# Hybrid layer: chunked delta-rule recurrence and causal latent attention, jointly projected

A Trainium2 kernel in Tile, and a series of changes to it. Each change is traced through the code, then its result is given.

The kernel normalises and modulates x, turns it into split high and low fp32r tiles `hTh` and `hTl`, and forms the `w_in` projections with three matmuls per k in `mm3`. Eight units of four 64-token chunks then run through `prep`, `products`, `invert`, `tmat`, `chain` and `post` in a hand-placed pipeline, while the generator `fill` puts projection matmuls between them. `chain` carries a per-head state through PSUM tag rc and gathers the output in tag ry, with the state and the values stacked by rows in `ST`. Attention follows per head pair and causal block, and a last stage multiplies both branches with the gated `w_out` and adds x. Semaphores, slot reuse and queue order come from the framework, from the tags, `bufs` counts and priorities in the code.

## The inputs

The reference program's inputs, by name, type and shape:

~~~text
x: float32 [1, 1024, 1024]
c: float32 [1, 1024]
positions: int32 [1, 1024]
norm_g: float32 [1, 1024]
w_ada: float32 [1, 1024, 3072]
b_ada: float32 [1, 3072]
w_in: float32 [1, 1024, 3360]
w_vmix_down: float32 [0, 1024, 32]
mu_shift: float32 [1, 1664]
mu_vmix: float32 [0, 32]
w0: float32 [1, 512]
w_decay_up: float32 [1, 64, 512]
a0: float32 [1, 512]
w_iclr_up: float32 [1, 64, 512]
v0: float32 [0, 512]
w_vmix_up: float32 [0, 32, 512]
k_k: float32 [1, 512]
k_a: float32 [1, 512]
r_k: float32 [1, 8, 64]
lnx_w: float32 [1, 512]
lnx_b: float32 [1, 512]
q_norm_g: float32 [1, 384]
kv_norm_g: float32 [1, 256]
w_uq: float32 [1, 384, 768]
w_ukv: float32 [1, 256, 1024]
w_out: float32 [1, 1024, 1024]
final_g: float32 [1024]
~~~

## The kernel

This version passes the check below. Parts that the changes do not touch are left out, as marked.

~~~python
import math
from contextlib import ExitStack, contextmanager
import numpy as np
import concourse.bass as bass
import concourse.tile as tile
from concourse import mybir
from concourse._compat import with_exitstack
F32 = mybir.dt.float32
F32R = mybir.dt.float32r
BF16 = mybir.dt.bfloat16
I32 = mybir.dt.int32
AF = mybir.ActivationFunctionType
ALU = mybir.AluOpType
AX = mybir.AxisListType
PSUM = bass.MemoryType.PSUM
DRAM = bass.MemoryType.DRAM
P = 128
S = 1024
D = 1024
NK = D // P
HALF = 512
H = 8
NP = 4
RW = 512
C = 64
NC_ = S // C
O_LORA = 1536
O_GR = 1664
O_CQ = 2176
O_CKV = 2560
O_KR = 2816
O_GM = 2848
EPS = 1e-6
GN_EPS = 64e-5
KAPPA = math.exp(-0.5)
QUICK = (20, 100)
BKR = 4
BV = 2
CB = {"GA": 10, "rq": 3, "KB": 2, "ST": 2, "N": 1}
AHEAD = 2
PTB = 3
ORDER = tuple((s, i) for s in range(2) for i in range(8))
EARLY = 58
AHS = (58, 59)
QKS = (1, 2, 3, 4, 5, 6, 8, 9, 10, 11, 12)
WRAW = 2
PREP = ((0, 0, 1, 2, 3, 15, 15), (4, 4, 5, 6, 7, 13, 13), (9, 9, 10, 11, 12, 14, 14), (0, 0, 1, 2, 3, 5, 5))
PROD = ((17, 19), (15, 18), (17, 21), (9, 13))
BONUS = (12, 1, 1)
TURN = ((2, 13, 14), (2, 5, 6), (2, 5, 6))
FETCH = (11, 8, 11, 1)
TMAT = ((16, 18), (15, 17), (15, 17), (13, 15))
POST = ((1, 1, 5, 5, 8), (0, 0, 9, 9, 13))
EVAC = 120
QT_ = 256
STEPS = (20, 20, 24, 24, 24, 24, 24, 24, 24, 24, 14)
RATE = (2.3, 2.2, 1.69, 1.69, 1.69, 1.69, 1.69, 1.69, 1.69, 1.69, 1)
SCALE = 96 ** -0.5
_COLS = [("c", 8), ("norm_g", 8), ("b_shift", 8), ("b_scale", 8), ("mu", 13), ("a0", 4), ("k_k", 4),
         ("k_a", 4), ("r_k", 4), ("lnx_w", 8), ("lnx_b", 8), ("q_g", 3), ("kv_g", 2),
         ("inv", 1), ("sgn", 1), ("hs_a", 1), ("hs_b", 1), ("ones", 1), ("pw", 1)]
_COL = {}
for _n, _k in _COLS:
    _COL[_n] = sum(k for _, k in _COLS[: len(_COL)])
NCOL = sum(k for _, k in _COLS)
_CST = [("ident", 128), ("blk", 128), ("cum", 128), ("m_a", 128), ("m_b", 128), ("caus", 128)]
_CS = {}
for _n, _k in _CST:
    _CS[_n] = (sum(k for _, k in _CST[: len(_CS)]), _k)
NCST = sum(k for _, k in _CST)
@with_exitstack
def hymba_kernel(ctx: ExitStack, tc: tile.TileContext, x, pos, cols, cst, winit, w_ada, b_gate, w_in, w_lora, w0,
                 w_uqn, w_uqr, w_k, w_v, w_out, final_g, out, dbg=None):
    nc = tc.nc
    V, A, G, T, SY = nc.vector, nc.scalar, nc.gpsimd, nc.tensor, nc.sync
    def tap(name, ap):
        if dbg is not None and name in dbg:
            SY.dma_start(dbg[name], ap)
    def pool(stack, name, bufs=1, **kw):
        if kw.get("space") is not DRAM:
            kw["reuse_waits"] = "tile"
        return stack.enter_context(tc.tile_pool(name=name, bufs=bufs, **kw))
    const = pool(ctx, "const")
    dram = pool(ctx, "dram", space=DRAM)
    colt = const.tile([P, NCOL], F32, name="colt")
    SY.dma_start(colt[:], cols)
    cstt = const.tile([P, NCST], F32, name="cstt")
    def col(name, i=0):
        return colt[:, _COL[name] + i: _COL[name] + i + 1]
    def cs(name):
        a, n = _CS[name]
        return cstt[:, a: a + n]
    ident = cs("ident")
    identb = const.tile([P, P], BF16, name="identb")
    causb = const.tile([P, P], BF16, name="causb")
    rs = [const.tile([P, 8], F32, name=f"rs{i}") for i in range(2)]
    d_cos = dram.tile([P, S], F32, name="d_cos")
    d_sin = dram.tile([P, S], F32, name="d_sin")
    d_gate = dram.tile([1, D], F32, name="d_gate")
    d_bv = [dram.tile([P, S], F32, name=f"d_bv{p}") for p in range(NP)]
    d_rkv = {(n, p): dram.tile([P, S], F32, name=f"d_{n}{p}") for n in "rkv" for p in range(NP)}
    d_y = [dram.tile([P, S], F32, name=f"d_y{p}") for p in range(NP)]
    d_gr = [dram.tile([P, S], F32, name=f"d_gr{p}") for p in range(NP)]
    d_gm = [dram.tile([P, S], F32, name=f"d_gm{p}") for p in range(NP)]
    d_c = [dram.tile([P, S], F32, name=f"d_c{p}") for p in range(5)]
    d_kr = dram.tile([2, 32, S], F32, name="d_kr")
    d_n = [dram.tile([32, 32, 32], F32, name=f"d_n{i}") for i in range(8)]
    d_w = [dram.tile([32, 32, 32], F32, name=f"d_w{i}") for i in range(8)]
    d_qr = dram.tile([2, H, 32, S], F32, name="d_qr")
# ... lines 110 to 114 left out
    hTh = [hpool.tile([P, S], F32R, name=f"hTh{k}") for k in range(NK)]
    hTl = [hpool.tile([P, S], F32R, name=f"hTl{k}") for k in range(NK)]
    w_in_r = w_in.rearrange("(k p) n -> p k n", p=P)
    def load_w(c0, m, dst=wpool, nb=4, src=wpool, nr=WRAW):
        parts = []
        for q in range(2):
            ks = slice(q * 4, q * 4 + 4)
            raw = src.tile([P, 4, P], F32, tag="wraw", name="wraw", bufs=nr)
            hi = dst.tile([P, 4, P], F32R, tag="whi", name="whi", bufs=nb - 1)
            lo = dst.tile([P, 4, P], F32R, tag="wlo", name="wlo", bufs=nb - 1)
            SY.dma_start(raw[:, :, :m], w_in_r[:, ks, c0:c0 + m])
            A.copy(hi[:, :, :m], raw[:, :, :m])
            G.tensor_tensor(lo[:, :, :m], raw[:, :, :m], hi[:, :, :m].bitcast(F32), ALU.subtract)
            parts.append((hi, lo))
        return parts
    def mm3(ps, m, w, hsl, k, first, last):
        hi, lo = w[k // 4]
        a, b = hTh[k][:, hsl], hTl[k][:, hsl]
        T.matmul(ps[:m], lhsT=hi[:, k % 4, :m], rhs=a, start=first, stop=False)
        T.matmul(ps[:m], lhsT=hi[:, k % 4, :m], rhs=b, start=False, stop=False)
        T.matmul(ps[:m], lhsT=lo[:, k % 4, :m], rhs=a, start=False, stop=last)
# ... lines 136 to 143 left out
    LW = lwp.tile([P, S], F32, name="LW")
    hpi = lwp.tile([P, 1], F32, name="hpi")
    V.memset(hpi[:], math.pi / 2)
    a0h = lwp.tile([P, 4], F32, name="a0h")
    V.tensor_scalar(a0h[:], colt[:, _COL["a0"]:_COL["a0"] + 4], 0.5, None, ALU.mult)
    kah = lwp.tile([P, 4], F32, name="kah")
    V.tensor_scalar(kah[:], colt[:, _COL["k_a"]:_COL["k_a"] + 4], 0.5, None, ALU.mult)
    kam = lwp.tile([P, 4], F32, name="kam")
    V.tensor_scalar(kam[:], kah[:], -1.0, 1.0, ALU.mult, ALU.add)
    omu = lwp.tile([P, 13], F32, name="omu")
# ... lines 154 to 158 left out
    def etile(nm):
        return evp.tile([P, HALF], F32, tag="e2", name=nm, bufs=3)
    def first(f):
        def g(*a):
            with tc.high_priority(offset=EVAC):
                f(*a)
        return g
    def evac_shift(ti, dest):
        carry = []
        @first
        def f(h, ps):
# ... lines 170 to 172 left out
            if h == 0:
                cy = evp.tile([P, 1], F32, tag="cy", name="cy", bufs=4)
# ... lines 175 to 185 left out
        return f
    def evac_gate(dst):
        @first
        def f(h, ps):
            tg = etile("tg")
            A.activation(tg[:], ps[:], AF.Tanh, scale=0.5)
            V.scalar_tensor_tensor(tg[:], tg[:], 1.0, ps[:], ALU.add, ALU.mult)
            SY.dma_start(dst[:, h * HALF:(h + 1) * HALF], tg[:])
        return f
    cc = colt[:, _COL["c"]:_COL["c"] + 8]
    csil = const.tile([P, 8], F32, name="csil")
# ... lines 197 to 200 left out
    GROUP = [(O_LORA, evac_shift(12, None)), (RW, evac_shift(4, ("k", 0))), (RW + P, evac_shift(5, ("k", 1)))]
    with ExitStack() as s0:
        st = pool(s0, "st0")
        xt = [ch.tile([P, D], F32, tag=t, name=f"xt{i}", bufs=CB[t])
              for i, t in enumerate(("rq", "rq", "rq", "KB", "KB", "ST", "ST", "N"))]
        bs1 = st.tile([P, 8], F32, name="bs1")
        V.tensor_scalar(bs1[:], colt[:, _COL["b_scale"]:_COL["b_scale"] + 8], 1.0, None, ALU.add)
        def load_ada(kt):
            parts = []
            for q in range(4):
                t = ch.tile([P, 2, 2, P], F32, tag="GA", name="wa", bufs=CB["GA"])
                for g in range(2):
                    SY.dma_start(t[:, :, g, :], w_ada_r[:, 2 * q:2 * q + 2, g * D + kt * P:g * D + (kt + 1) * P])
                parts += [t[:, 0], t[:, 1]]
            return parts
        def load_x(i):
            SY.dma_start(xt[i][:], x[i * P:(i + 1) * P, :])
            ss = st.tile([P, 1], F32, tag="ss", name="ss", bufs=8)
            A.activation(hTl[i][:], xt[i][:], AF.Square, accum_out=ss[:])
            V.tensor_scalar(ss[:], ss[:], 1.0 / D, EPS, ALU.mult, ALU.add)
            G.tensor_tensor(ss[:], ss[:], col("pw"), ALU.pow)
            V.tensor_scalar(xt[i][:], xt[i][:], ss[:], None, ALU.mult)
        def modulation(kt):
            w = wa.pop(kt)
            ma = st.tile([P, 2, P], F32, tag="ma", name="ma", bufs=2)
            V.tensor_scalar(ma[:], w[0], csil[:, 0:1], None, ALU.mult)
            for e in range(1, 8):
                V.scalar_tensor_tensor(ma[:], w[e], csil[:, e:e + 1], ma[:], ALU.mult, ALU.add)
            mp = psA.tile([P, 2], F32, tag="rp", name="mp")
            for g in range(2):
                T.matmul(mp[:, g:g + 1], lhsT=ma[:, g, :], rhs=col("ones"), start=True, stop=True)
            sc = st.tile([P, 2], F32, tag="sc", name="sc", bufs=3)
            V.tensor_scalar(sc[:, 0:1], mp[:, 0:1], col("b_shift", kt), None, ALU.add)
            V.tensor_scalar(sc[:, 1:2], mp[:, 1:2], bs1[:, kt:kt + 1], col("norm_g", kt), ALU.add, ALU.mult)
            scs[kt] = sc
        def turn_x(kt, h):
            hs = slice(h * HALF, (h + 1) * HALF)
            sc = scs[kt]
            tp = psA.tile([P, HALF], F32, tag="rp", name="tp")
            for j in range(4):
                T.transpose(tp[:, j * P:(j + 1) * P], xt[h * 4 + j][:, kt * P:(kt + 1) * P], ident)
            hf = st.tile([P, HALF], F32, tag="hf", name="hf", bufs=2)
            A.activation(hf[:], tp[:], AF.Identity, scale=sc[:, 1:2], bias=sc[:, 0:1])
            A.copy(hTh[kt][:, hs], hf[:])
            V.tensor_tensor(hTl[kt][:, hs], hf[:], hTh[kt][:, hs].bitcast(F32), ALU.subtract)
# ... lines 246 to 252 left out
        SY.dma_start(cstt[:], cst)
        V.tensor_copy(identb[:], ident)
        V.tensor_copy(causb[:], cs("caus"))
        ws = [load_w(GROUP[0][0], P)]
        ws.append(load_w(GROUP[1][0], P, src=st))
        for i in range(4, 8):
            load_x(i)
        ws.append(load_w(GROUP[2][0], P, st, 3, st))
        acc = [[(psM if m == 0 else psA).tile([P, HALF], F32, tag=t, name=f"acc{m}{h}", bufs=1 if m == 1 else 2)
                for h, t in enumerate(tags)] for m, tags in enumerate((("mm", "mm"), ("rc", "ry"), ("rt", "rt")))]
        seq = [(0, 0), (1, 0), (0, 1), (1, 1)] + [(kt, h) for kt in range(2, NK) for h in range(2)]
        modulation(0)
        turn_x(*seq[0])
        for i, (kt, h) in enumerate(seq):
            if i + 1 < len(seq):
                k2 = seq[i + 1][0]
                if k2 not in scs:
                    modulation(k2)
                    if k2 + 1 < NK:
                        wa[k2 + 1] = load_ada(k2 + 1)
                turn_x(*seq[i + 1])
            for m in range(3):
                mm3(acc[m][h], P, ws[m], slice(h * HALF, (h + 1) * HALF), kt, kt == 0, kt == NK - 1)
        for m in range(3):
            for h in range(2):
# ... lines 278 to 281 left out
    def proj(c0, m, evac):
        def steps(w):
            for h in range(2):
                ps = psM.tile([P, HALF], F32, tag="mm", name="mm")
                for k in range(NK):
                    mm3(ps, m, w, slice(h * HALF, (h + 1) * HALF), k, k == 0, k == NK - 1)
                    if k == NK - 1:
                        evac(h, ps)
                    yield
        return lambda: load_w(c0, m), steps
    def shift_tile(p, nm):
        ti = {"r": 0, "k": 4, "v": 8}[nm] + p
        return proj(ti * P, P, evac_shift(ti, (nm, p)))
    def latent(which, c0, n, base):
        def ev(i):
            def f(h, ps):
# ... lines 298 to 302 left out
                sp = psM.tile([P, 4], F32, tag="mm", name="lps")
# ... lines 304 to 315 left out
    def scale_ckv():
        for h in range(2):
# ... lines 318 to 324 left out
            ps = psM.tile([P, HALF], F32, tag="mm", name="rps")
# ... lines 326 to 357 left out
    def rotate(x, n, hs, dst, tile=None, tabs=None):
        swap = [(i + 16) % 32 for i in range(32)]
        tile = tile or (lambda nm, dt=F32: evp.tile([P, HALF], dt, tag="e2", name=nm, bufs=3))
# ... lines 361 to 377 left out
    def krope():
        def ev(h, ps):
            hs = slice(h * HALF, (h + 1) * HALF)
            kr = etile("kraw")
            A.copy(kr[0:32], ps[0:32])
            rotate(kr, 32, hs, [d_kr[j, :, hs] for j in range(2)])
        return proj(O_KR, 32, ev)
    tm = pool(left, "tm")
    kbp = pool(top, "kbp", side="right")
    TTs = [ch.tile([P, 8, C], F32, name=f"TT{i}") for i in range(2)]
# ... lines 388 to 390 left out
    def t2(nm, shape=(P, 8, C)):
        return tm.tile(list(shape), F32, tag="t2", name=nm, bufs=5)
    def flat(t):
        return t[:].rearrange("p c t -> p (c t)")
    def pairs(un):
        return [(a, 2 * un["g"] + a, slice(a * QT_, (a + 1) * QT_)) for a in range(2)]
    def load_rkv(un, nm):
        t = (vp if nm == "v" else rkvp).tile([P, 2 * QT_], F32, tag="v" if nm == "v" else "kr", name=nm,
                                             bufs=BV if nm == "v" else BKR)
        for a, p, aq in pairs(un):
            assert (nm, p, un["t"] // 2) in stored, (nm, p, un)
            SY.dma_start(t[:, aq], d_rkv[nm, p][:, un["ts"]])
        return t
    def prep(un):
        cp = slice(un["g"] * 2 * P, (un["g"] + 1) * 2 * P)
        k = load_rkv(un, "k")
        wl = tm.tile([P, 2, P], F32, tag="wl", name="wl")
        SY.dma_start(wl[:].rearrange("p a n -> p (a n)"), w_lora[:, cp])
        w0b = tm.tile([P, 2, P], F32, tag="w0b", name="w0b")
# ... lines 410 to 414 left out
        ps = psA.tile([P, 4, P], F32, tag="rp", name="zps")
        aps = psA.tile([P, HALF], F32, tag="rp", name="aps")
# ... lines 417 to 431 left out
        ps = psA.tile([P, HALF], F32, tag="rp", name="nps")
# ... lines 433 to 435 left out
        rn = tm.tile([P, 8], F32, tag="rn", name="rn", bufs=2)
# ... lines 437 to 445 left out
        ps = psA.tile([P, 8, C], F32, tag="rp", name="cps")
        for i in range(4):
            T.matmul(flat(ps)[:, i * P:(i + 1) * P], lhsT=z[:, i, :], rhs=cs("cum"), start=True, stop=True)
        E = tm.tile([P, 8, C + 1], F32, tag="E", name="E")
# ... lines 450 to 453 left out
        eL = ch.tile([P, 8], F32, tag="eL", name="eL", bufs=4)
# ... lines 455 to 457 left out
        ps = psA.tile([P, HALF], F32, tag="rp", name="kps")
# ... lines 459 to 463 left out
        kb = kbp.tile([P, 8, 2, C], F32, tag="kb", name="kb", bufs=2)
        rq = ch.tile([P, 8, 2, C], F32, tag="rq", name="rq", bufs=CB["rq"])
# ... lines 466 to 469 left out
        un["kwr"] = kwr = tm.tile([P, HALF], F32, tag="kwr", name="kwr")
# ... lines 471 to 479 left out
    def bonus(un):
        ps = psA.tile([P, HALF], F32, tag="rp", name="bps")
        T.matmul(ps[:], lhsT=cs("blk"), rhs=un["kwr"][:], start=True, stop=True)
        v = un["v"] = load_rkv(un, "v")
        bv = t2("bv0", (P, HALF))
        V.tensor_tensor(bv[:], ps[:], v[:], ALU.mult)
        for a, p, aq in pairs(un):
            SY.dma_start(d_bv[p][:, un["ts"]], bv[:, aq])
    def products(un, q):
        kb, rq = un["kb"], un["rq"]
        pp = [psA.tile([P, 4, P], F32, tag="rp", name="gps") for _ in range(2)]
        for i in range(4):
            c = q * 4 + i
            for s in range(2):
                rows = slice(s * 64, s * 64 + 64)
                T.matmul(pp[s][:, i, :], lhsT=kb[rows, c, :, :].rearrange("p a t -> p (a t)"),
                         rhs=rq[rows, c, :, :].rearrange("p a t -> p (a t)"), start=True, stop=True)
        dn = d_n[un["n"]][:].rearrange("(s q c b) i j -> s q b i c j", s=2, q=2, b=2)
        for s in range(2):
            mk = cs("m_b" if s else "m_a")
            ga = ch.tile([P, 4, P], F32, tag="GA", name="GA", bufs=CB["GA"])
            un["GA"][s][q] = ga
            V.tensor_tensor(ga[:], pp[s][:], mk[:, None, :].to_broadcast([P, 4, P]), ALU.mult)
            for b in range(2):
                rr = slice(s * 64 + b * 32, s * 64 + b * 32 + 32)
                SY.dma_start(dn[s, q, b], ga[rr, :, b * 32:b * 32 + 32])
    def alloc_b(un):
        un["KB"] = ch.tile([P, 2, 8, C], F32, tag="KB", name="KB", bufs=CB["KB"])
        un["ST"] = ch.tile([P, 8, 2, C], F32, tag="ST", name="ST", bufs=CB["ST"])
    def turn_kb(un):
        ps = [psA.tile([P, 8, C], F32, tag="rt", name="tps") for _ in range(2)]
        for c in range(8):
            for s in range(2):
                rows = slice(s * 64, s * 64 + 64)
                T.transpose(ps[s][:, c, :], un["kb"][rows, c, :, :].rearrange("p a t -> p (a t)"), ident[rows, rows])
        for s in range(2):
            A.activation(un["KB"][:, s], ps[s][:], AF.Copy, scale=col("hs_b" if s else "hs_a"))
    def turn_v(un, q):
        qs = slice(q * 4, q * 4 + 4)
        ps = psA.tile([64, 4, P], F32, tag="rt", name="vps")
        for i in range(4):
            c = q * 4 + i
            T.transpose(ps[:, i, :], un["v"][:, c * C:(c + 1) * C], ident)
        A.copy(un["ST"][64:128, qs, 0, :], ps[:, :, 0:64])
        A.copy(un["ST"][0:64, qs, 1, :], ps[:, :, 64:128])
    def invert(un):
        i = un["n"]
        N = ch.tile([P, 32, 32], F32, tag="N", name="N", bufs=CB["N"])
        for q in range(4):
            SY.dma_start(N[q * 32:(q + 1) * 32], d_n[i][:])
        W = ch.tile([P, 8, 32], F32, tag="W", name="W")
        SY.dma_start(W[:].rearrange("p i t -> p (i t)"), winit)
        tp = ch.tile([P, 128], F32, tag="wtmp", name="wtmp")
        for u in range(31):
            n, m = u // 4 + 1, 31 - u
            t = tp[:, :n * m].rearrange("p (i t) -> p i t", i=n)
            V.tensor_tensor(t, W[:, 0:n, u:u + 1].to_broadcast([P, n, m]),
                            N[:, u:u + 1, u + 1:32].to_broadcast([P, n, m]), ALU.mult)
            V.tensor_tensor(W[:, 0:n, u + 1:32], W[:, 0:n, u + 1:32], t, ALU.subtract)
        d = d_w[i][:].rearrange("n (i q) t -> q n i t", q=4)
        for q in range(4):
            SY.dma_start(d[q], W[q * 32:(q + 1) * 32])
    def fetch(un):
        i = un["n"]
        TT = un["TT"] = TTs[i % 2]
        dw = d_w[i][:].rearrange("(s c b) i j -> s b i c j", s=2, b=2)
        W1 = ch.tile([P, 8, 32], F32, tag="W1", name="W1")
        T1 = un["T1"] = ch.tile([P, 8, 32], F32, tag="T1", name="T1")
        for s in range(2):
            a = s * 64
            SY.dma_start(W1[a:a + 32], dw[s, 0])
            SY.dma_start(TT[a + 32:a + 64, :, 32:64], dw[s, 1])
            SY.dma_start(TT[a:a + 32, :, 0:32], dw[s, 0])
            V.transpose(flat(T1)[a:a + 32], flat(W1)[a:a + 32])
    def tmat(un):
        GA, TT, T1 = un["GA"], un["TT"], un["T1"]
        ps = psA.tile([P, 8, 32], F32, tag="rt", name="y1ps")
        for c in range(8):
            for s in range(2):
                a = s * 64
                T.matmul(ps[a + 32:a + 64, c, :], lhsT=GA[s][c // 4][a:a + 32, c % 4, 32:64], rhs=T1[a:a + 32, c, :],
                         start=True, stop=True)
        Y1 = ch.tile([P, 8, 32], F32, tag="Y1", name="Y1")
        A.mul(Y1[32:64], ps[32:64], -1.0)
        V.tensor_scalar(Y1[96:128], ps[96:128], -1.0, None, ALU.mult)
        yield
        ps = psA.tile([P, 8, 32], F32, tag="rt", name="y2ps")
        for c in range(8):
            for s in range(2):
                a = s * 64
                T.matmul(ps[a:a + 32, c, :], lhsT=Y1[a + 32:a + 64, c, :], rhs=TT[a + 32:a + 64, c, 32:64],
                         start=True, stop=True)
        A.copy(TT[0:32, :, 32:64], ps[0:32])
        V.tensor_copy(TT[64:96, :, 32:64], ps[64:96])
        for q in range(2):
            A.copy(GA[0][q][0:64, :, 0:C], un["rq"][0:64, q * 4:q * 4 + 4, 0, :])
            A.copy(GA[1][q][64:128, :, 0:C], un["rq"][64:128, q * 4:q * 4 + 4, 0, :])
        yield
    @contextmanager
    def quick(un):
        with tc.high_priority(offset=QUICK[un["n"] > 5]):
            yield
    def chain(un, nxt):
        ST, GA, TT, KB, rq, eL = (un[n] for n in ("ST", "GA", "TT", "KB", "rq", "eL"))
        lo, hi = slice(0, 64), slice(64, 128)
        rows = (lo, hi)
        Sv = un.get("S")
        if Sv is None:
            G.memset(ST[0:64, 0:8:4, 0, :], 0.0)
            G.memset(ST[64:128, 0:8:4, 1, :], 0.0)
        ps = psA.tile([P, 3, 2, C], F32, tag="rc", name="rc", bufs=1)
        Y = un["Y"] = psA.tile([P, 8, C], F32, tag="ry", name="Y", bufs=1)
        for i in range(4):
            last = i == 3 and nxt is None
            cc = [a * 4 + i for a in range(2)]
            for a in range(2):
                for s in range(2):
                    T.matmul(ps[rows[s], 0, a, :], lhsT=GA[s][a][:, i, 0:C], rhs=ST[:, cc[a], s, :], start=True, stop=True)
            X = ch.tile([P, 2, C], F32, tag="X", name="X", bufs=2)
            with quick(un):
                A.copy(X[:], ps[:, 0])
            yield
            for a in range(2):
                for s in range(2):
                    T.matmul(ps[rows[s], 1, a, :], lhsT=TT[rows[s], cc[a], :], rhs=X[rows[s], a, :], start=True, stop=True)
            with quick(un):
                A.mul(ST[lo, i:8:4, 0, :], ps[lo, 1], -1.0)
                A.mul(ST[hi, i:8:4, 1, :], ps[hi, 1], -1.0)
            yield
            Sn = None if last else ch.tile([P, 2, C], F32, tag="S", name="S", bufs=2)
            for a in range(0 if last else 2):
                for s in range(2 if Sv else 0):
                    T.matmul(ps[rows[s], 2, a, :], lhsT=ident[rows[s], rows[s]], rhs=Sv[rows[s], a, :],
                             start=True, stop=False)
                for s in range(2):
                    T.matmul(ps[rows[s], 2, a, :], lhsT=KB[:, s, cc[a], :], rhs=ST[:, cc[a], s, :],
                             start=Sv is None, stop=True)
            if not last:
                dst, n = (ST, i + 1) if i < 3 else (nxt["ST"], 0)
                with quick(un):
                    for a in range(2):
                        for s in range(2):
                            A.mul(dst[rows[s], a * 4 + n, s, :], ps[rows[s], 2, a, :], eL[rows[s], cc[a]:cc[a] + 1])
                    for a in range(2):
                        A.mul(Sn[:, a], ps[:, 2, a], eL[:, cc[a]:cc[a] + 1])
            for a in range(2):
                for s in range(2 if Sv else 0):
                    T.matmul(Y[rows[s], cc[a], :], lhsT=rq[rows[s], cc[a], 1, :], rhs=Sv[rows[s], a, :],
                             start=True, stop=False)
                for s in range(2):
                    T.matmul(Y[rows[s], cc[a], :], lhsT=GA[s][a][:, i, C:2 * C], rhs=ST[:, cc[a], s, :],
                             start=Sv is None, stop=True)
            Sv = Sn
            if i == 3 and nxt:
                nxt["S"] = Sv
            yield
    def post(un):
        Y = un["Y"]
        ys = evp.tile([P, 8, C], F32, tag="p2", name="ys", bufs=2)
        A.copy(ys[:], Y[:])
        s1 = evp.tile([P, 8], F32, tag="s1", name="s1")
        V.tensor_reduce(s1[:], ys[:], AX.X, ALU.add)
        V.tensor_scalar(s1[:], s1[:], 1.0 / C, None, ALU.mult)
        G.tensor_tensor(ys[:], ys[:], s1[:, :, None].to_broadcast([P, 8, C]), ALU.subtract)
        yield
        y2 = evp.tile([P, 8, C], F32, tag="p2", name="y2", bufs=2)
        A.activation(y2[:], ys[:], AF.Square)
        s2 = evp.tile([P, 8], F32, tag="s2", name="s2")
        V.tensor_reduce(s2[:], y2[:], AX.X, ALU.add)
        V.tensor_scalar(s2[:], s2[:], 1.0 / C, GN_EPS, ALU.mult, ALU.add)
        G.tensor_tensor(s2[:], s2[:], col("pw").to_broadcast([P, 8]), ALU.pow)
        G.tensor_tensor(ys[:], ys[:], s2[:, :, None].to_broadcast([P, 8, C]), ALU.mult)
        yield
        for q in range(2):
            last = un["n"] == 7
            p = 2 * un["g"] + q
            ps = (psM if last else psA).tile([64, 4, P], F32, tag="mm" if last else "rt", name="ytps")
            for i in range(4):
                T.transpose(ps[:, i, :], ys[:, q * 4 + i, :], ident)
            for s in range(2):
                rows = slice(s * 64, s * 64 + 64)
                A.activation(y2[rows, q * 4:q * 4 + 4, :], ps[:, :, rows], AF.Identity,
                             scale=col("lnx_w", 2 * p + s)[0:64], bias=col("lnx_b", 2 * p + s)[0:64])
            yield
        bv = evp.tile([P, HALF], F32, tag="p2", name="bv", bufs=2)
        for a, p, aq in pairs(un):
            SY.dma_start(bv[:, aq], d_bv[p][:, un["ts"]])
        y2f = y2[:].rearrange("p c t -> p (c t)")
        G.tensor_tensor(y2f, bv[:], y2f, ALU.add)
        gr = evp.tile([P, HALF], F32, tag="p2", name="gr", bufs=2)
        for a, p, aq in pairs(un):
            SY.dma_start(gr[:, aq], d_gr[p][:, un["ts"]])
        V.tensor_tensor(gr[:], y2f, gr[:], ALU.mult)
        for a, p, aq in pairs(un):
            SY.dma_start(d_y[p][:, un["ts"]], gr[:, aq])
        yield
    def gate_r(p):
        return proj(O_GR + p * P, P, evac_gate(d_gr[p]))
    def gate_m(p):
        return proj(O_GM + p * P, P, evac_gate(d_gm[p]))
    st2, st2b = ctx.enter_context(ExitStack()), ExitStack()
    lat = {}
    def split_to(hi, lo, src, hi_eng="act", lo_eng="dve"):
        if hi_eng == "act":
            A.copy(hi, src)
        else:
            G.tensor_scalar(hi, src, 1.0, 1.0, ALU.mult, ALU.mult)
        (V if lo_eng == "dve" else G).tensor_tensor(lo, src, hi.bitcast(F32), ALU.subtract)
    def load_c(n, base, nm):
        cpool[nm] = pool(st2, nm)
        chi, clo = [[cpool[nm].tile([P, S], F32R, tag="c", name=f"{nm}{w}{i}", bufs=2 * n) for i in range(n)] for w in "hl"]
        for h in range(2):
            hs = slice(h * HALF, (h + 1) * HALF)
            for i in range(n):
                t = etile("cr")
                SY.dma_start(t[:], d_c[base + i][:, hs])
                split_to(chi[i][:, hs], clo[i][:, hs], t[:])
        return chi, clo
    def load_up(w, g, n, c0, m, tag, raws, his, bufs=1):
        hi = his.tile([P, n, m], F32R, tag=tag + "h", name=tag + "h", bufs=bufs)
        lo = his.tile([P, n, m], F32R, tag=tag + "l", name=tag + "l", bufs=bufs)
        raw_ = []
        for k in range(n):
            raw_.append(raws(tag + "r")[:, :m])
            SY.dma_start(raw_[k], w[k * P:(k + 1) * P, c0:c0 + m])
        for k in range(n):
            raw = raw_[k]
            G.tensor_scalar(raw, raw, col(g, k), 1.0, ALU.mult, ALU.mult)
            split_to(hi[:, k], lo[:, k], raw)
        return hi, lo
    def up(ps, n, w, c0, m, ct, hs):
        hi, lo = w
        chi, clo = ct
        for k in range(n):
            T.matmul(ps, lhsT=hi[:, k, c0:c0 + m], rhs=chi[k][:, hs], start=k == 0, stop=False)
            T.matmul(ps, lhsT=hi[:, k, c0:c0 + m], rhs=clo[k][:, hs], start=False, stop=False)
            T.matmul(ps, lhsT=lo[:, k, c0:c0 + m], rhs=chi[k][:, hs], start=False, stop=k == n - 1)
            if k < n - 1:
                yield
    def load_qk(hp, raws=etile):
        return (load_up(w_k, "kv_g", 2, hp * P, P, "wk", raws, b1), load_up(w_uqn, "q_g", 3, hp * P, P, "wq", raws, b1))
    def heads_qk(hp, w, bank):
        wk, wq = w
        for n, w, ct, dst in ((2, wk, lat["ckv"], KT), (3, wq, lat["cq"], QT)):
            for h in range(2):
                hs = slice(h * HALF, (h + 1) * HALF)
                ps = bank()
                yield from up(ps[:], n, w, 0, P, ct, hs)
                for s in range(2):
                    rows = slice(s * 64, s * 64 + 64)
                    t = dst[hp % 2]
                    A.copy(t[0:64, s, 0, hs], ps[rows])
                    V.tensor_tensor(t[0:64, s, 1, hs], ps[rows], t[0:64, s, 0, hs].bitcast(F32), ALU.subtract)
                yield
        for s in range(2):
            G.dma_start(QT[hp % 2][64:96, s], d_qr[:, 2 * hp + s].rearrange("j r t -> r j t"))
    KT, QT = [], []
    def qk_tiles(pool, b):
        KT.append(pool.tile([96, 2, 2, S], F32R, name=f"kt{b}"))
        QT.append(pool.tile([96, 2, 2, S], F32R, name=f"qt{b}"))
        for s in range(2):
            G.dma_start(KT[b][64:96, s], d_kr[:].rearrange("j r t -> r j t"))
    def latents():
        nonlocal b1
        left.close()
        b1 = pool(st2, "b1")
        lat["cq"] = load_c(3, 0, "cq")
        lat["wr"] = [load_up(w_uqr, "q_g", 3, 0, P, "wq", etile, b1)]
        yield
        top.close()
        lat["ckv"] = load_c(2, 3, "ckv")
        yield
    def values():
        nonlocal Vt
        right.close()
        Vt = pool(st2, "vt").tile([P, 8, NP, 2, 2, C], F32R, name="Vt")
        ckv = lat["ckv"]
        with ExitStack() as s2:
            b2 = pool(s2, "b2v")
            def raws(nm):
                return b2.tile([P, HALF], F32, tag="raw", name=nm, bufs=4)
            def qrope(i, h):
                hs = slice(h * HALF, (h + 1) * HALF)
                ps = psM.tile([P, HALF], F32, tag="mm", name="qrps")
                yield from up(ps[:], 3, lat["wr"][i], 0, P, lat["cq"], hs)
                q1 = b2.tile([P, HALF], F32, tag="q1", name="q1", bufs=2)
                A.copy(q1[:], ps[:])
                rotate(q1, P, hs, [d_qr[j, 4 * i:4 * i + 4, :, hs].rearrange("h r t -> (h r) t") for j in range(2)],
                       lambda nm, dt=F32: b2.tile([P, HALF], dt, tag=nm, name=nm, bufs=2), tabs)
                yield
# ... lines 770 to 772 left out
            for d in (d_cos, d_sin):
                tabs.append(b2.tile([P, S], F32, name="tabs", tag="tabs", bufs=2))
                SY.dma_start(tabs[-1][:], d[:])
            yield from qrope(0, 0)
            for i in range(8):
                ps = psM.tile([P, HALF], F32, tag="mm", name="vps")
# ... lines 779 to 794 left out
        yield from heads_qk(0, w, lambda: psM.tile([P, HALF], F32, tag="mm", name="qkps"))
    cpool, Vt, b1 = {}, None, None
    units = [dict(n=i, g=i // 4, t=i % 4, ts=slice(i % 4 * QT_, (i % 4 + 1) * QT_)) for i in range(8)]
    def gate_row():
        for q in range(4):
            qs = slice(q * 256, (q + 1) * 256)
            gs = wpool.tile([1, 256], F32, tag="gs", name="gs")
            SY.dma_start(gs[:], b_gate[:, qs])
            ag = wpool.tile([P, 256], F32, tag="ag", name="ag")
            for e in range(8):
                wg = wpool.tile([P, 256], F32, tag="wg", name="wg", bufs=2)
# ... lines 806 to 813 left out
            gp = psM.tile([1, 256], F32, tag="mm", name="gp")
# ... lines 815 to 823 left out
    def filler():
        ws = [tiles[0][0]()]
        gr, tb = gate_row(), tables()
        for i, (_, steps) in enumerate(tiles):
            if i + 1 < len(tiles):
                ws.append(tiles[i + 1][0]())
            if i >= 6:
                next(tb, None)
                next(tb, None)
            if i == 16:
                yield from scale_ckv()
            if i >= 3:
                next(gr, None)
            yield from steps(ws[i])
        while not turned:
            yield
        yield from values()
    def late(n):
        return min(n, 2) + (n == 7)
    def after(n):
        at_ = {}
        def put(j, f):
            at_.setdefault(j, []).append(f)
# ... lines 847 to 872 left out
    turned, la = [], latents()
    fill = filler()
    debt = 0.0
    for n in range(11):
        at_ = after(n)
        rec = chain(units[n - 2], units[n - 1] if n not in (5, 9) else None) if 2 <= n < 10 else None
        for j in range(STEPS[n]):
            if rec is not None and j % 2 == 0:
                next(rec, None)
            for f in at_.pop(j, ()):
# ... lines 883 to 911 left out
    rss = b1.tile([P, 8], F32, name="rss")
    V.tensor_scalar(rss[:], rs[0][:], SCALE, None, ALU.mult)
    rsn = b1.tile([P, 8], F32, name="rsn")
    V.tensor_scalar(rsn[:], rs[0][:], -SCALE, None, ALU.mult)
    PTs, probs, tail, ocs, od = {}, {}, [], {}, {}
    def scores(hp, s, i):
# ... lines 918 to 921 left out
        sp = psB.tile([P, S], F32, tag="s", name="sp", bufs=2)
# ... lines 923 to 931 left out
    def softmax_a(i, sp):
        n = (i + 1) * P
        mx = at.tile([P, 1], F32, tag="mx", name="mx", bufs=4)
        V.reduce_max(mx[:], sp[:, 0:n], axis=AX.X)
        V.tensor_scalar(mx[:], mx[:], rsn[:, i:i + 1], None, ALU.mult)
        return mx
    def softmax_b(i, sp, mx):
        n = (i + 1) * P
        pr = at.tile([P, S], F32, tag="pr", name="pr", bufs=3)
        sm = at.tile([P, 1], F32, tag="sm", name="sm", bufs=4)
        A.activation(pr[:, 0:n], sp[:, 0:n], AF.Exp, scale=rss[:, i:i + 1], bias=mx[:], accum_out=sm[:])
        V.reciprocal(sm[:], sm[:])
        for a in range(0, n, HALF):
            e = min(n, a + HALF)
            G.tensor_scalar(pr[:, a:e], pr[:, a:e], sm[:], 1.0, ALU.mult, ALU.mult)
        return pr
    def turn_pe(hp, s, i, j0, pr):
        m = min(4, i + 1 - j0)
        tp = psB.tile([P, 4, P], F32, tag="tp", name="tp", bufs=2)
        for j in range(m):
            T.transpose(tp[:, j, :], pr[:, (j0 + j) * P:(j0 + j + 1) * P], ident)
        return tp
    def turn_evac(hp, s, i, j0, tp):
        m = min(4, i + 1 - j0)
        g, b = i // 2, i % 2
        th, tl = PTs[hp, s, g][j0 // 4]
        bs = slice(b * P, (b + 1) * P)
        A.copy(th[:, 0:m, bs], tp[:, 0:m])
        V.tensor_tensor(tl[:, 0:m, bs], tp[:, 0:m], th[:, 0:m, bs].bitcast(F32), ALU.subtract)
    def mix(hp, s, g):
        nj = 2 * g + 2
        PT = PTs.pop((hp, s, g))
        op = ops[:, g % 2]
        for j in range(nj):
            a = P if j == nj - 1 else 0
            th, tl = PT[j // 4]
            lw = Vt[:, j, hp, s, :, :].rearrange("p a d -> p (a d)")
            T.matmul(op[:, a:256], lhsT=lw, rhs=th[:, j % 4, a:256], start=j == 0, stop=False)
            T.matmul(op[:, a:256], lhsT=lw, rhs=tl[:, j % 4, a:256], start=False, stop=j == nj - 1)
        return op
    def gate(hp, s, g, op):
# ... lines 973 to 976 left out
        if hp not in ocs:
            ocs[hp] = at.tile([P, S], F32, tag="oc", name="oc", bufs=1)
        oc = ocs[hp][:, gs]
        if s == 0:
            od[g] = at.tile([P, 256], F32, tag="od", name="od", bufs=4)
# ... lines 982 to 985 left out
    ops = psQ.tile([P, 2, 256], F32, name="op")
    seq = [(hp, s, i) for hp in range(NP) for s, i in ORDER]
    N = len(seq)
    wo, yh, yl = {}, {}, {}
    def load_wo(n, k, hi, lo, pool_=None, gb=None):
        ns = slice(n * HALF, (n + 1) * HALF)
        if gb is None:
            raw, g = etile("wor"), etile("gb")[:]
            SY.dma_start(g, d_gate[:, ns].to_broadcast([P, HALF]))
        else:
            raw, g = pool_.tile([P, HALF], F32, tag="wor", name="wor", bufs=2), gb[:, ns]
        SY.dma_start(raw[:], w_out[k * P:(k + 1) * P, ns])
        G.tensor_tensor(raw[:], raw[:], g, ALU.mult)
        split_to(hi, lo, raw[:])
        wo[n, k] = (hi, lo)
    def omm(ps, n, k, i, first, last):
        ts_ = slice(i * P, (i + 1) * P)
        hi, lo = wo[n, k]
        T.matmul(ps, lhsT=yh[k][:, ts_], rhs=hi, start=first, stop=False)
        T.matmul(ps, lhsT=yh[k][:, ts_], rhs=lo, start=False, stop=False)
        T.matmul(ps, lhsT=yl[k][:, ts_], rhs=hi, start=False, stop=last)
    def ctile(nm, name):
        return cpool[nm].tile([P, S], F32R, tag="c", name=name, bufs=6 if nm == "cq" else 4)
    def split_y(k):
        for h in range(2):
            hs = slice(h * HALF, (h + 1) * HALF)
            if k < 6:
                yr = etile("yr")
                SY.dma_start(yr[:], (d_y[k] if k < 4 else d_gm[k - 4])[:, hs])
                yr = yr[:]
            else:
                yr = yg[k - 4][:, hs]
            split_to(yh[k][:, hs], yl[k][:, hs], yr)
            yield
    def ahead():
        for k in range(4):
            if k < 2:
                t = ctile("cq", f"wo{k}")
                load_wo(0, k, t[:, 0:HALF], t[:, HALF:S])
                yield
            yh[k], yl[k] = (ctile("cq" if k > 1 else "ckv", f"y{w}{k}") for w in "hl")
            if k < 2:
                yield from split_y(k)
    fill, wqk, qk = None, {}, None
    wqk[1] = load_qk(1)
    with tc.high_priority(offset=0):
        for t in range(-AHEAD, N + 2):
            sp = mx = op = None
            if 0 <= t + AHEAD < N:
                hp, s, i = seq[t + AHEAD]
                if (t + AHEAD) % 16 == 0:
                    yg[hp] = yp_pool.tile([P, S], F32, name=f"yg{hp}", tag="yg", bufs=2)
                    SY.dma_start(yg[hp][:], d_gm[hp][:])
                    if qk is not None:
                        for _ in qk:
                            pass
                    qk = None
                sp = scores(hp, s, i)
            if sp is not None:
                hp, s, i = seq[t + AHEAD]
                mx = softmax_a(i, sp)
            if 0 <= t < N:
                hp, s, i = seq[t]
                if (hp, s, i // 2) not in PTs:
                    PTs[hp, s, i // 2] = [[at.tile([P, 4, 256], F32R, tag=f"PT{w}", name=f"PT{w}", bufs=PTB) for w in "hl"]
# ... lines 1051 to 1064 left out
            if t >= 0:
                k, r = divmod(t, 16)
                if r == 0 and k + 1 < NP:
                    qk = heads_qk(k + 1, wqk.pop(k + 1), lambda: psQ.tile([P, HALF], F32, tag="qk", name="qkps"))
# ... lines 1069 to 1081 left out
    for p in range(NP):
        tap(f"yg{p}", (yg[p] if p > 1 else d_gm[p])[:])
    o1a = pool(ctx, "o1a")
    o1 = pool(ctx, "o1b", side="right")
    psC = pool(ctx, "psC", 8, space=PSUM)
    late = ExitStack()
    for ins in tail:
        late.enter_context(tc.issue_after(ins))
    gb = o1.tile([P, D], F32, name="gb")
    SY.dma_start(gb[:], d_gate[:].to_broadcast([P, D]))
    for n in range(2):
        for k in range(2 - 2 * n, 8):
            if n == 0:
                if k >= 4:
                    yh[k], yl[k] = (o1.tile([P, S], F32R, name=f"y{w}{k}") for w in "hl")
                for _ in split_y(k):
                    pass
            if n == 1 and k < 2:
                t = ctile("cq", f"wo{k}")
                t = t[:, 0:HALF], t[:, HALF:S]
            else:
                t = (o1 if (n, k) in ((1, 6), (1, 7)) else o1a).tile([P, 2, HALF], F32R, tag="wo", name="wo",
                                                                    bufs=2 if (n, k) in ((1, 6), (1, 7)) else 8)
                t = t[:, 0], t[:, 1]
            load_wo(n, k, *t, o1, gb)
    late.close()
    fg = o1.tile([P, D], F32, name="fg")
    SY.dma_start(fg[:], final_g.to_broadcast([P, D]))
    G.tensor_scalar(fg[:], fg[:], math.sqrt(D), 1.0, ALU.mult, ALU.mult)
    pso = [psC.tile([P, HALF], F32, tag="po", name="po") for _ in range(8)]
    for k in range(8):
        for i in range(8):
            omm(pso[i][:], 0, k, i, k == 0, k == 7)
    xo, s0 = [], o1.tile([P, 8], F32, name="s0")
    def square(xr, acc):
        jk = evp.tile([P, HALF], F32, tag="p2", name="jk", bufs=2)
        A.activation(jk[:], xr[:], AF.Square, accum_out=acc)
    for i in range(8):
        xr = o1.tile([P, HALF], F32, name=f"xo{i}")
        SY.dma_start(xr[:], x[i * P:(i + 1) * P, 0:HALF])
        xo.append(xr)
        with tc.high_priority(offset=400):
            V.tensor_tensor(xr[:], xr[:], pso[i][:], ALU.add)
        square(xr, s0[:, i:i + 1])
    for i in range(8):
        ps = psC.tile([P, HALF], F32, tag="po", name="po")
        for k in range(8):
            omm(ps[:], 1, k, i, k == 0, k == 7)
        xr = o1.tile([P, HALF], F32, tag="xr1", name="xr1", bufs=2)
        SY.dma_start(xr[:], x[i * P:(i + 1) * P, HALF:D])
        V.tensor_tensor(xr[:], xr[:], ps[:], ALU.add)
        ss = o1.tile([P, 1], F32, tag="oss", name="oss", bufs=2)
        square(xr, ss[:])
        V.tensor_scalar(ss[:], ss[:], s0[:, i:i + 1], D * EPS, ALU.add, ALU.add)
        G.tensor_tensor(ss[:], ss[:], col("pw"), ALU.pow)
        for n, t in enumerate((xo[i], xr)):
            ns = slice(n * HALF, (n + 1) * HALF)
            V.scalar_tensor_tensor(t[:], t[:], ss[:], fg[:, ns], ALU.mult, ALU.mult)
            SY.dma_start(out[i * P:(i + 1) * P, ns], t[:])
def _layout(inputs):
    f = {k: np.asarray(v) for k, v in inputs.items()}
    def c(v):
        return np.ascontiguousarray(v)
    def colpack(v):
        return v.reshape(-1, P).T
    def two(v):
        return np.repeat(v.reshape(H, 1, 64), 2, axis=1).reshape(-1)
# ... lines 1149 to 1156 left out
    parts["inv"] = np.tile(inv.astype(np.float32), 8)
    parts["sgn"] = np.tile(np.repeat(np.array([-1.0, 1.0], np.float32), 16), 4)
# ... lines 1159 to 1188 left out
def kernel(**inputs):
    import concourse.bacc as _bacc
    from concourse.bass_utils import run_bass_kernel_spmd as _run
    arrays = _layout(inputs)
    nc = _bacc.Bacc("TRN2", target_bir_lowering=False, num_devices=1)
    args = [nc.dram_tensor(f"in_{n}", a.shape, mybir.dt.from_np(a.dtype), kind="ExternalInput").ap()
            for n, a in arrays.items()]
    out = nc.dram_tensor("out_0", (S, D), F32, kind="ExternalOutput").ap()
    with tile.TileContext(nc) as tc:
        hymba_kernel(tc, *args, out)
    r = _run(nc, [{f"in_{n}": a for n, a in arrays.items()}], core_ids=[0])
    return r.results[0]["out_0"].reshape(1, S, D)
~~~

## The check

Each version is built for the chip and then run in the instruction-level simulator with its race detector on. The run must end, and the outputs must be finite and agree with the reference within bounds. A version can fail by a data race (a PSUM bank conflict among them), a semaphore race, a deadlock, NaN or inf, wrong values, a read of memory that it has not written, or a refusal by the build. The simulator fills memory that was never written with NaN and refuses most reads of bytes that still belong to an earlier tile. Tile gives a tile its slot at its first write; tiles of one tag take their slots in the order in which the code first writes them, while other ready work may be reordered; a deadlock over slots is found when the kernel is built.

## Change 1, to the kernel above

~~~diff
--- before.py
+++ after.py
@@ -637,6 +637,13 @@
         Y = un["Y"]
         ys = evp.tile([P, 8, C], F32, tag="p2", name="ys", bufs=2)
         A.copy(ys[:], Y[:])
+        last = un["n"] == 7
+        def fetched(nm, src):
+            t = etile(nm) if last else evp.tile([P, HALF], F32, tag="p2", name=nm, bufs=2)
+            for a, p, aq in pairs(un):
+                SY.dma_start(t[:, aq], src[p][:, un["ts"]])
+            return t
+        early = [fetched("bv", d_bv), fetched("gr", d_gr)] if last else None
         s1 = evp.tile([P, 8], F32, tag="s1", name="s1")
         V.tensor_reduce(s1[:], ys[:], AX.X, ALU.add)
         V.tensor_scalar(s1[:], s1[:], 1.0 / C, None, ALU.mult)
@@ -651,7 +658,6 @@
         G.tensor_tensor(ys[:], ys[:], s2[:, :, None].to_broadcast([P, 8, C]), ALU.mult)
         yield
         for q in range(2):
-            last = un["n"] == 7
             p = 2 * un["g"] + q
             ps = (psM if last else psA).tile([64, 4, P], F32, tag="mm" if last else "rt", name="ytps")
             for i in range(4):
@@ -661,14 +667,10 @@
                 A.activation(y2[rows, q * 4:q * 4 + 4, :], ps[:, :, rows], AF.Identity,
                              scale=col("lnx_w", 2 * p + s)[0:64], bias=col("lnx_b", 2 * p + s)[0:64])
             yield
-        bv = evp.tile([P, HALF], F32, tag="p2", name="bv", bufs=2)
-        for a, p, aq in pairs(un):
-            SY.dma_start(bv[:, aq], d_bv[p][:, un["ts"]])
+        bv = early[0] if last else fetched("bv", d_bv)
         y2f = y2[:].rearrange("p c t -> p (c t)")
         G.tensor_tensor(y2f, bv[:], y2f, ALU.add)
-        gr = evp.tile([P, HALF], F32, tag="p2", name="gr", bufs=2)
-        for a, p, aq in pairs(un):
-            SY.dma_start(gr[:, aq], d_gr[p][:, un["ts"]])
+        gr = early[1] if last else fetched("gr", d_gr)
         V.tensor_tensor(gr[:], y2f, gr[:], ALU.mult)
         for a, p, aq in pairs(un):
             SY.dma_start(d_y[p][:, un["ts"]], gr[:, aq])
@@ -728,12 +730,12 @@
                 for s in range(2):
                     rows = slice(s * 64, s * 64 + 64)
                     t = dst[hp % 2]
-                    A.copy(t[0:64, s, 0, hs], ps[rows])
-                    V.tensor_tensor(t[0:64, s, 1, hs], ps[rows], t[0:64, s, 0, hs].bitcast(F32), ALU.subtract)
+                    evacs[:] = [A.copy(t[0:64, s, 0, hs], ps[rows]),
+                                V.tensor_tensor(t[0:64, s, 1, hs], ps[rows], t[0:64, s, 0, hs].bitcast(F32), ALU.subtract)]
                 yield
         for s in range(2):
             G.dma_start(QT[hp % 2][64:96, s], d_qr[:, 2 * hp + s].rearrange("j r t -> r j t"))
-    KT, QT = [], []
+    KT, QT, evacs = [], [], []
     def qk_tiles(pool, b):
         KT.append(pool.tile([96, 2, 2, S], F32R, name=f"kt{b}"))
         QT.append(pool.tile([96, 2, 2, S], F32R, name=f"qt{b}"))
@@ -1027,7 +1029,10 @@
             if k < 2:
                 yield from split_y(k)
     fill, wqk, qk = None, {}, None
-    wqk[1] = load_qk(1)
+    with ExitStack() as behind:
+        for i_ in evacs:
+            behind.enter_context(tc.issue_after(i_.ins))
+        wqk[1] = load_qk(1)
     with tc.high_priority(offset=0):
         for t in range(-AHEAD, N + 2):
             sp = mx = op = None
@@ -1090,7 +1095,7 @@
     gb = o1.tile([P, D], F32, name="gb")
     SY.dma_start(gb[:], d_gate[:].to_broadcast([P, D]))
     for n in range(2):
-        for k in range(2 - 2 * n, 8):
+        for k in range(2 - 2 * n, 8 - 2 * n):
             if n == 0:
                 if k >= 4:
                     yh[k], yl[k] = (o1.tile([P, S], F32R, name=f"y{w}{k}") for w in "hl")
@@ -1120,9 +1125,12 @@
         xr = o1.tile([P, HALF], F32, name=f"xo{i}")
         SY.dma_start(xr[:], x[i * P:(i + 1) * P, 0:HALF])
         xo.append(xr)
-        with tc.high_priority(offset=400):
-            V.tensor_tensor(xr[:], xr[:], pso[i][:], ALU.add)
+        add = V.tensor_tensor(xr[:], xr[:], pso[i][:], ALU.add)
         square(xr, s0[:, i:i + 1])
+        if i in (2, 4):
+            with tc.issue_after(add.ins):
+                t = o1.tile([P, 2, HALF], F32R, tag="wo", name="wo", bufs=2)
+                load_wo(1, 5 + i // 2, t[:, 0], t[:, 1], o1, gb)
     for i in range(8):
         ps = psC.tile([P, HALF], F32, tag="po", name="po")
         for k in range(8):
~~~

The change fetches bv and gr early into e2 tiles for the last unit's post, queues load_qk(1) behind the last heads_qk evacuations, and loads wo[1,6] and wo[1,7] inside the residual-add loop. Two things are to be checked: whether the e2 slots held by early can be released without waiting on a later e2 tile, and whether wo[1,6] and wo[1,7] are written before omm reads them.

For unit 7, `early` writes `bv` and `gr` through `etile`, whose tag e2 has three slots, so two are taken. `bv` ends with `G.tensor_tensor(y2f, bv[:], y2f, ALU.add)`, and `gr` ends with its product and the store into `d_y`. The work in post that leads to these uses `ys` and `y2` of tag p2, `s1`, `s2` and two `mm` tiles; post asks for no further e2 tile, so its own instructions give both slots back. `load_qk(1)` needs five raws, two for wk and three for wq, and each is freed by its own `split_to`. The `issue_after` edges lead back to evacuations that read `mm` tiles and write QT, not e2.

`range(2 - 2 * n, 8 - 2 * n)` stops at k 5 for n == 1. At i == 2 and i == 4, `5 + i // 2` is 6 and 7, and each load takes one of the two wo slots of `o1`. Both entries stand in `wo` before the second loop calls `omm`, so its matmuls depend on the `A.copy` and the subtraction. `add` reads only `xr` and `pso[i]`, which closes no circle.

Verdict: it passes the check.

Result: the version passed the check.

## Change 2, to the kernel above

~~~diff
--- before.py
+++ after.py
@@ -1090,7 +1090,7 @@
     gb = o1.tile([P, D], F32, name="gb")
     SY.dma_start(gb[:], d_gate[:].to_broadcast([P, D]))
     for n in range(2):
-        for k in range(2 - 2 * n, 8):
+        for k in range(2 - 2 * n, 8 - 2 * n):
             if n == 0:
                 if k >= 4:
                     yh[k], yl[k] = (o1.tile([P, S], F32R, name=f"y{w}{k}") for w in "hl")
@@ -1100,8 +1100,7 @@
                 t = ctile("cq", f"wo{k}")
                 t = t[:, 0:HALF], t[:, HALF:S]
             else:
-                t = (o1 if (n, k) in ((1, 6), (1, 7)) else o1a).tile([P, 2, HALF], F32R, tag="wo", name="wo",
-                                                                    bufs=2 if (n, k) in ((1, 6), (1, 7)) else 8)
+                t = o1a.tile([P, 2, HALF], F32R, tag="wo", name="wo", bufs=8)
                 t = t[:, 0], t[:, 1]
             load_wo(n, k, *t, o1, gb)
     late.close()
@@ -1120,9 +1119,12 @@
         xr = o1.tile([P, HALF], F32, name=f"xo{i}")
         SY.dma_start(xr[:], x[i * P:(i + 1) * P, 0:HALF])
         xo.append(xr)
-        with tc.high_priority(offset=400):
-            V.tensor_tensor(xr[:], xr[:], pso[i][:], ALU.add)
+        add = V.tensor_tensor(xr[:], xr[:], pso[i][:], ALU.add)
         square(xr, s0[:, i:i + 1])
+        if i in (2, 4):
+            with tc.issue_after(add.ins):
+                t = o1.tile([P, 2, HALF], F32R, tag="wo", name="wo", bufs=2)
+                load_wo(1, 5 + i // 2, t[:, 0], t[:, 1], o1, gb)
     for i in range(8):
         ps = psC.tile([P, HALF], F32, tag="po", name="po")
         for k in range(8):
~~~

The change loads wo[1,6] and wo[1,7] inside the first residual-add loop, ordered by tc.issue_after, drops that loop's high priority, and gives all earlier wo tiles to o1a. Two things are to be checked: whether the eight o1a wo slots serve all tiles loaded before the loop without a circular wait, and whether wo[1,6] and wo[1,7] are complete before omm reads them.

For n == 0 the loop runs k 2 to 7 and takes six wo tiles. For n == 1 it now runs k 0 to 5: k 0 and 1 use `ctile`, k 2 to 5 take four. Ten tiles share the eight slots of `o1a`, so those of (1, 4) and (1, 5) wait for two n == 0 tiles. The last readers of an n == 0 tile are the eight calls `omm(pso[i][:], 0, k, i, k == 0, k == 7)` of its k. They need `wo[0, k]`, `yh[k]`, `yl[k]` and eight `po` banks, and no n == 1 weight, so the slots come free.

At i == 2 and i == 4, `5 + i // 2` gives 6 and 7. The two tiles have two slots in `o1`, a separate pool, and need no slot of another wo tile; their raws follow those of (1, 4) and (1, 5) in the two `wor` slots, which come free with the splits of these. `load_wo` fills `wo[1, 6]` and `wo[1, 7]` before the second loop is traced, so each `omm` there depends on the `A.copy` and the subtraction. `issue_after` holds VectorE's subtraction behind `add`, which reads `xr` and `pso[i]` alone. Without the high priority only the order of ready work changes.

Verdict: it passes the check.

Result: the version passed the check.

## Change 3, on top of change 1

~~~diff
--- before.py
+++ after.py
@@ -258,8 +258,8 @@
         for i in range(4, 8):
             load_x(i)
         ws.append(load_w(GROUP[2][0], P, st, 3, st))
-        acc = [[(psM if m == 0 else psA).tile([P, HALF], F32, tag=t, name=f"acc{m}{h}", bufs=1 if m == 1 else 2)
-                for h, t in enumerate(tags)] for m, tags in enumerate((("mm", "mm"), ("rc", "ry"), ("rt", "rt")))]
+        acc = [[(psM if m == 0 else psA).tile([P, HALF], F32, tag=t, name=f"acc{m}{h}", bufs=1 if m else 2)
+                for h, t in enumerate(tags)] for m, tags in enumerate((("mm", "mm"), ("rc", "ry"), ("rt", "w")))]
         seq = [(0, 0), (1, 0), (0, 1), (1, 1)] + [(kt, h) for kt in range(2, NK) for h in range(2)]
         modulation(0)
         turn_x(*seq[0])
@@ -507,16 +507,15 @@
         un["KB"] = ch.tile([P, 2, 8, C], F32, tag="KB", name="KB", bufs=CB["KB"])
         un["ST"] = ch.tile([P, 8, 2, C], F32, tag="ST", name="ST", bufs=CB["ST"])
     def turn_kb(un):
-        ps = [psA.tile([P, 8, C], F32, tag="rt", name="tps") for _ in range(2)]
-        for c in range(8):
-            for s in range(2):
-                rows = slice(s * 64, s * 64 + 64)
-                T.transpose(ps[s][:, c, :], un["kb"][rows, c, :, :].rearrange("p a t -> p (a t)"), ident[rows, rows])
         for s in range(2):
-            A.activation(un["KB"][:, s], ps[s][:], AF.Copy, scale=col("hs_b" if s else "hs_a"))
+            ps = psA.tile([P, 8, C], F32, tag="rt", name="tps", bufs=1)
+            rows = slice(s * 64, s * 64 + 64)
+            for c in range(8):
+                T.transpose(ps[:, c, :], un["kb"][rows, c, :, :].rearrange("p a t -> p (a t)"), ident[rows, rows])
+            A.activation(un["KB"][:, s], ps[:], AF.Copy, scale=col("hs_b" if s else "hs_a"))
     def turn_v(un, q):
         qs = slice(q * 4, q * 4 + 4)
-        ps = psA.tile([64, 4, P], F32, tag="rt", name="vps")
+        ps = psA.tile([64, 4, P], F32, tag="rt", name="vps", bufs=1)
         for i in range(4):
             c = q * 4 + i
             T.transpose(ps[:, i, :], un["v"][:, c * C:(c + 1) * C], ident)
@@ -527,8 +526,10 @@
         N = ch.tile([P, 32, 32], F32, tag="N", name="N", bufs=CB["N"])
         for q in range(4):
             SY.dma_start(N[q * 32:(q + 1) * 32], d_n[i][:])
-        W = ch.tile([P, 8, 32], F32, tag="W", name="W")
-        SY.dma_start(W[:].rearrange("p i t -> p (i t)"), winit)
+        W = psA.tile([P, 8, 32], F32, tag="w", name="W", bufs=1)
+        Ws = ch.tile([P, 8, 32], F32, tag="W", name="Ws")
+        SY.dma_start(flat(Ws), winit)
+        A.copy(W[:], Ws[:])
         tp = ch.tile([P, 128], F32, tag="wtmp", name="wtmp")
         for u in range(31):
             n, m = u // 4 + 1, 31 - u
@@ -536,9 +537,10 @@
             V.tensor_tensor(t, W[:, 0:n, u:u + 1].to_broadcast([P, n, m]),
                             N[:, u:u + 1, u + 1:32].to_broadcast([P, n, m]), ALU.mult)
             V.tensor_tensor(W[:, 0:n, u + 1:32], W[:, 0:n, u + 1:32], t, ALU.subtract)
+        A.copy(Ws[:], W[:])
         d = d_w[i][:].rearrange("n (i q) t -> q n i t", q=4)
         for q in range(4):
-            SY.dma_start(d[q], W[q * 32:(q + 1) * 32])
+            SY.dma_start(d[q], Ws[q * 32:(q + 1) * 32])
     def fetch(un):
         i = un["n"]
         TT = un["TT"] = TTs[i % 2]
@@ -553,7 +555,7 @@
             V.transpose(flat(T1)[a:a + 32], flat(W1)[a:a + 32])
     def tmat(un):
         GA, TT, T1 = un["GA"], un["TT"], un["T1"]
-        ps = psA.tile([P, 8, 32], F32, tag="rt", name="y1ps")
+        ps = psA.tile([P, 8, 32], F32, tag="rt", name="y1ps", bufs=1)
         for c in range(8):
             for s in range(2):
                 a = s * 64
@@ -563,7 +565,7 @@
         A.mul(Y1[32:64], ps[32:64], -1.0)
         V.tensor_scalar(Y1[96:128], ps[96:128], -1.0, None, ALU.mult)
         yield
-        ps = psA.tile([P, 8, 32], F32, tag="rt", name="y2ps")
+        ps = psA.tile([P, 8, 32], F32, tag="rt", name="y2ps", bufs=1)
         for c in range(8):
             for s in range(2):
                 a = s * 64
@@ -659,7 +661,8 @@
         yield
         for q in range(2):
             p = 2 * un["g"] + q
-            ps = (psM if last else psA).tile([64, 4, P], F32, tag="mm" if last else "rt", name="ytps")
+            ps = (psM if last else psA).tile([64, 4, P], F32, tag="mm" if last else "rt", name="ytps",
+                                            bufs=2 if last else 1)
             for i in range(4):
                 T.transpose(ps[:, i, :], ys[:, q * 4 + i, :], ident)
             for s in range(2):
@@ -1105,8 +1108,7 @@
                 t = ctile("cq", f"wo{k}")
                 t = t[:, 0:HALF], t[:, HALF:S]
             else:
-                t = (o1 if (n, k) in ((1, 6), (1, 7)) else o1a).tile([P, 2, HALF], F32R, tag="wo", name="wo",
-                                                                    bufs=2 if (n, k) in ((1, 6), (1, 7)) else 8)
+                t = o1a.tile([P, 2, HALF], F32R, tag="wo", name="wo", bufs=8)
                 t = t[:, 0], t[:, 1]
             load_wo(n, k, *t, o1, gb)
     late.close()
~~~

The change moves invert's W into a PSUM tile of new tag w, staged through Ws, cuts rt to one buffer, and evacuates turn_kb's halves in turn. Two things are to be checked: whether each rt tile can be evacuated without waiting on a later rt tile, and whether every V.tensor_tensor in invert takes at most one PSUM input and leaves W's values unchanged.

`turn_kb` now takes one rt tile per s, writes eight transposes into it and evacuates it with `A.activation` before the next s needs the slot. `turn_v` empties its tile into `ST`, `tmat` its two into `Y1` and `TT`, and post its own into `y2`. In each of them the evacuation is written before the next yield or the next rt tile, so no rt tile has an access left when another is first written. The slots of KB and ST come back through `chain`, whose PSUM tags are rc and ry. In phase 0 both accumulators of m == 2 are live together, and they now have a tag each, rt and w. Every printed rt call passes `bufs=1`, so the tag's count agrees.

In `invert` the product reads W in PSUM and N in SBUF, and the subtraction reads W in PSUM and `t` in SBUF. That is one PSUM input each, the limit that the PSUM page of the Trainium skill gives for VectorE, and the fp32 output meets its 4-byte rule. W is 1 KiB per partition, inside one bank. `Ws` brings in `winit`, `A.copy(Ws[:], W[:])` takes the result out after turn 30, and the four stores read `Ws`, so the values pass unchanged.

Verdict: it passes the check.

Result: the version passed the check.

## Change 4, to the kernel above

~~~diff
--- before.py
+++ after.py
@@ -571,9 +571,6 @@
                          start=True, stop=True)
         A.copy(TT[0:32, :, 32:64], ps[0:32])
         V.tensor_copy(TT[64:96, :, 32:64], ps[64:96])
-        for q in range(2):
-            A.copy(GA[0][q][0:64, :, 0:C], un["rq"][0:64, q * 4:q * 4 + 4, 0, :])
-            A.copy(GA[1][q][64:128, :, 0:C], un["rq"][64:128, q * 4:q * 4 + 4, 0, :])
         yield
     @contextmanager
     def quick(un):
~~~

The change removes from tmat the copies of rq plane 0 into the first C columns of GA[0] and GA[1]. Two things are to be checked: whether GA[s][a][rows[s], i, 0:C] holds the factor that must multiply the state in ST when chain forms X, and whether the columns C:2C of GA read for Y are independent of those copies.

`products` writes all 128 rows of each GA tile with `pp[s]` times a mask. On `rows[s]`, columns 0 to 63 hold the matrix that is to be inverted: its two diagonal 32-blocks go to `dn`, and `tmat` reads the block at `32:64` for `y1ps`. `chain` then multiplies `GA[s][a][:, i, 0:C]` with `ST[:, cc[a], s, :]`, whose `rows[s]` are the state. The factor due there is rq plane 0, which only the removed copies put in. Now the matrix itself multiplies the state. Both are 64 by 64, so every shape fits, and all bytes are written and finite.

The columns `C:2 * C` read for Y lie outside `0:C`, so the copies never touched them. Y is still reached through `ST`: X passes through `TT`, and `A.mul(ST[lo, i:8:4, 0, :], ps[lo, 1], -1.0)` stores the result, which both Y and the next state read.

In the first chunk the memset state is zero and the term vanishes. In each of the other 15 of the 16 chunks of a sequence X gets a wrong state term, which the recurrence carries on, so the output is wrong.

Verdict: it gives wrong values.

Result: the version gave wrong values.

~~~text
output 0 (1, 1024, 1024): relative error 8.194e-01 (under 2e-2 is asked for); farthest at (0, 934, 847): 388.83258056640625 for -440.42950439453125
~~~
